# A change to a kernel

A Trainium2 kernel in raw Bass for eight cores. Each change is traced through the code before it is run; then its result is given, and at the end why.

## The inputs

From the reference program:

~~~python
D_MODEL = 1024
BATCH = 1
SEQ = 1024
DEPTH = 1
PLE_DIM = 256
HG_WIDTH = 512
HG_HEADS = 4
HG_DK = HG_WIDTH // HG_HEADS
HG_CHUNK = 64
AT_WIDTH = D_MODEL - HG_WIDTH
AT_HEAD_DIM = 64
AT_Q_HEADS = AT_WIDTH // AT_HEAD_DIM
AT_KV_HEADS = 2
AT_GROUP = AT_Q_HEADS // AT_KV_HEADS
WINDOW = 128
D_FF = 2816
CONV_W = 3
EPS = 1e-6
MASK_VALUE = -1e30
LB_FLOOR = 1e-30
SPLIT_SIZES = [HG_WIDTH, HG_WIDTH, HG_WIDTH, HG_WIDTH, AT_WIDTH,
               AT_KV_HEADS * AT_HEAD_DIM, AT_KV_HEADS * AT_HEAD_DIM]
IN_WIDTH = sum(SPLIT_SIZES)
kernel_name = "hymba_style_hgrn2_swa_sink_convffn_ple"
_drawn_inputs = setup_inputs
def setup_inputs(seed: int = 0) -> dict:
    key = jax.random.key(seed)
    ks = jax.random.split(key, 20)
    f32 = jnp.float32
    nrm = lambda k, shape, s: jax.random.normal(k, shape, f32) * s
    res_scale = (2.0 * DEPTH) ** -0.5
    return {
        "x": nrm(ks[0], (BATCH, SEQ, D_MODEL), 1.0),
        "p": nrm(ks[1], (DEPTH, BATCH, SEQ, PLE_DIM), 1.0),
        "g_mix": 1.0 + nrm(ks[2], (DEPTH, D_MODEL), 0.02),
        "w_in": nrm(ks[3], (DEPTH, D_MODEL, IN_WIDTH), D_MODEL ** -0.5),
        "lb_logits": nrm(ks[4], (DEPTH, HG_WIDTH), 0.1),
        "hg_norm_g": 1.0 + nrm(ks[5], (DEPTH, HG_WIDTH), 0.02),
        "attn_sinks": nrm(ks[6], (DEPTH, AT_Q_HEADS), 0.5),
        "w_out": nrm(ks[7], (DEPTH, D_MODEL, D_MODEL), D_MODEL ** -0.5 * res_scale),
        "g_ffn": 1.0 + nrm(ks[8], (DEPTH, D_MODEL), 0.02),
        "w_up": nrm(ks[9], (DEPTH, D_MODEL, 2 * D_FF), D_MODEL ** -0.5),
        "conv_w": nrm(ks[10], (DEPTH, CONV_W, D_FF), CONV_W ** -0.5),
        "conv_b": nrm(ks[11], (DEPTH, D_FF), 0.01),
        "w_down": nrm(ks[12], (DEPTH, D_FF, D_MODEL), D_FF ** -0.5 * res_scale),
        "g_ple": 1.0 + nrm(ks[13], (DEPTH, D_MODEL), 0.02),
        "w_ple_gate": nrm(ks[14], (DEPTH, D_MODEL, D_MODEL), D_MODEL ** -0.5),
        "w_ple_up": nrm(ks[15], (DEPTH, PLE_DIM, D_MODEL), PLE_DIM ** -0.5 * res_scale),
        "g_final": 1.0 + nrm(ks[16], (D_MODEL,), 0.02),
    }
def setup_inputs(seed=0):
    import zlib
    import numpy as np
    out = dict(_drawn_inputs(seed))
    spreads = {}
    factors = {'g_mix': 8.0,
     'hg_norm_g': 28.605,
     'attn_sinks': 200.0,
     'g_ffn': 5.658,
     'conv_b': 33.57,
     'g_ple': 200.0,
     'g_final': 23.358,
     'w_ple_gate': 9.067}
    for name, (base, spread) in spreads.items():
        noise = np.random.default_rng([zlib.crc32(name.encode()), seed]).standard_normal(out[name].shape)
        drawn = base * np.exp(spread * noise) if base else spread * noise
        out[name] = __import__('jax').numpy.asarray(drawn.astype(out[name].dtype))
    for name, factor in factors.items():
        out[name] = (out[name] * factor).astype(out[name].dtype)
    return out
~~~

## The kernel

This version passes the check below. Parts that the changes do not touch are left out, as marked.

~~~python
from contextlib import ExitStack
import numpy as np
import concourse.bass as bass
import concourse.mybir as mybir
F32 = mybir.dt.float32
F32R = mybir.dt.float32r
BF16 = mybir.dt.bfloat16
U16 = mybir.dt.uint16
ALU = mybir.AluOpType
ACT = mybir.ActivationFunctionType
AX = mybir.AxisListType
NCORES = 8
P = 128
S = 1024
D = 1024
OWN = S // NCORES
HALO = 2
OH = OWN + HALO
KEYS = OWN + P + 2
KT = D // P
NT = S // P
HH = 4
HW = HH * P
QH, KVH, DH = 8, 2, 64
GR = QH // KVH
F = 2816
FT = F // P
PD = 256
PK = PD // P
EPS = 1e-6
MASK_VALUE = -1e30
LB_FLOOR = 1e-30
LEVELS = 7
HALF = 512
G_MIX, G_FFN, G_PLE = 0, KT, 2 * KT
CONV_W = 3 * KT
CONV_B = CONV_W + 3 * FT
LB = CONV_B + FT
HGG = LB + HH
NVEC = 128
NGAIN = KT
UNIT = 1024
SLOTS = 11
EXTRA = 3
SPLIT_SLOTS = 4
DOWN_SLOTS = 6
GT_FROM, GT_EVERY = 2, 2
UP_LEAD = 4
GATE_LEAD = 3
EARLY_DOWN = 4
LAST_DOWN = FT - 4
WARM = 12
# ... lines 53 to 67 left out
def gate_tile(i):
    n, odd = divmod(i - GT_FROM, GT_EVERY)
    return n if not odd and 0 <= n < KT else None
UNITS = unit_order()
AT = {u: i for i, u in enumerate(UNITS)}
EXTRA_FROM = AT[("U", 0)]
def places():
    place, turn, before, last = [], [], [], {}
# ... lines 76 to 87 left out
PLACE, TURN, BEFORE = places()
SPLIT = {u: i for i, u in enumerate([u for u in UNITS if u[0] in "VKZE"] + [("D", i) for i in range(FT)])}
WHOLE = {u: i for i, u in enumerate(u for u in UNITS if u[0] in "QAGOUW")}
def trunk_kernel(nc, srcs, first_d, vecs_d, masks_d, level_mask_d, sink_d, sink_halo_d, pT_d, g_final_d, v_last_d, out_d):
    ctx = ExitStack()
    with ctx:
        def sb(scope, name, shape, dt=F32):
            return scope.enter_context(nc.sbuf_tensor(name, shape, dt))
        def sem(name):
            return ctx.enter_context(nc.semaphore(name))
        ident = sb(ctx, "ident", [P, P])
        ident_b = sb(ctx, "ident_b", [P, P], BF16)
# ... lines 100 to 103 left out
        masks_b = sb(ctx, "masks_b", [P, 2 * P + P + 1], BF16)
# ... lines 105 to 148 left out
        with ExitStack() as scope:
            R = sb(scope, "R", [P, S])
# ... lines 151 to 197 left out
                aq_halo = sb(inner, "aq_halo", [P, GR * HALO])
# ... lines 199 to 201 left out
                hmax = sb(inner, "hmax", [8, 3, KVH])
# ... lines 203 to 218 left out
            probs_halo = sb(scope, "probs_halo", [8, KVH, P + 1])
# ... lines 220 to 226 left out
        akT = sb(ctx, "akT", [P, KEYS])
# ... lines 228 to 230 left out
        B = [ctx.enter_context(nc.psum_tensor(f"B{n}", [P, HALF], F32)) for n in range(8)]
        FIRST = (("V", 0), ("x", 0))
        LATER_TILES = NT - 2
        X_PIECES = (range(6, 8), range(3, 6), range(0, 3))
        first = ring[:, LATER_TILES * P:UNIT + NGAIN + UNIT // 2]
        gain = ring[:, UNIT:UNIT + NGAIN]
        eps_col = stats[:, 14:15]
        def piece(kind, n):
            if kind == "V":
                return slice(UNIT // 2, UNIT) if n else slice(0, UNIT // 2)
            return slice(P * X_PIECES[n][0], P * X_PIECES[n][-1] + P)
        slot_in = [sem(f"slot_in{n}") for n in range(SLOTS + EXTRA)]
        names = """first_in second_in first_u_hi first_u_lo first_w_hi first_w_lo vecs_in masks_in sink_in p_in gain_in setup lb_step lb_exp masks_ready
            x_kept squared sq_step u_hi u_lo w_hi w_lo early_down_in gate_w_in gate_w_hi gate_w_lo split_used whole_used
            v_done v_out_act v_out_dve consts_ready sum_hi_ready sum_lo_ready spread root_ready half_ready rstd_step rstd_ready
            keys_out av_turned av_out z_ready sig f_ready k_ready own_kept kd_ready kd_turned
            kd_out state_done state_out v_last_out v_last_in rank_one state_last
            zq_ready sig_q q_ready masked q_level k_level total_ready att_zero level_product picked
            aq_out halo_out scored halo_scored max_step max_ready halo_max exped halo_exped sink_exped halo_sink_exped
            den_step normed normed_act halo_normed probs_turned halo_turned probsT_act probsT_dve halo_probsT
            attended y_att
            zg_ready sig_g o_ready o_out o_squared o_summed o_root o_step o_normed y_hg
            p_hi p_lo embed_out h1_ready u2_ready sq2_ready sq2_step h1_summed mean2 rstd2 diag2 spread2 R2_ready
            a_ready conv_step conv_sig g_ready h1_turned h1_kept g_hi_ready g_lo_ready down_done
            h2_ready h2_squared h2_sum h2_mean h2_rstd u3_turned u3_hi u3_lo gate_done gate_sig ple_ready ple_added
            fin_squared fin_sum gained fin_mean fin_rstd fin_act fin_dve stored""".split()
        s = {n: sem(n) for n in names}
        def slot(unit):
            if unit[0] == "D" and unit[1] < EARLY_DOWN:
                return wd_early[:, unit[1], :]
            at = PLACE[AT[unit]] * UNIT
            if at >= SLOTS * UNIT:
                return ring_extra[:, PLACE[AT[unit]] - SLOTS, :]
            at += NGAIN if at else 0
            return ring[:, at:at + UNIT]
        def arrived(eng, unit):
            if unit not in AT:
                eng.wait_ge(s["early_down_in"], 16 * EARLY_DOWN)
                return
            if unit in FIRST:
                eng.wait_ge(s["first_in"], 16)
            if unit == ("x", 0):
                eng.wait_ge(s["second_in"], 16)
            eng.wait_ge(slot_in[PLACE[AT[unit]]], 16 * TURN[AT[unit]])
        def freed(eng, unit):
            kind, n = unit
            if kind == "x":
                eng.wait_ge(s["u_lo"], n + 1)
                eng.wait_ge(s["squared"], n + 1)
                eng.wait_ge(s["x_kept"], n + 1)
            elif unit in SPLIT:
                eng.wait_ge(s["w_lo"], SPLIT[unit] + 1)
            else:
                eng.wait_ge(s["whole_used"], WHOLE[unit] + 1)
        def early_down(sp, ns):
            for n in ns:
                sp.dma_start(slot(("D", n)), srcs["D"][n]).then_inc(s["early_down_in"], 16)
        def gate_weights(sp, ns):
            for n in ns:
                sp.dma_start(gt_raw[:, n, :], srcs["T"][n]).then_inc(s["gate_w_in"], 16)
        def turned(k):
            return B[(6, 7, 3, 0)[k // 2]][:, P * (k % 2):P * (k % 2) + P]
        def parts(unit):
            if unit[0] == "D" and unit[1] % DOWN_SLOTS >= SPLIT_SLOTS:
                return ((down4_hi[:, :], down4_lo[:, :]), (down5_hi[:, :], down5_lo[:, :]))[unit[1] % DOWN_SLOTS - SPLIT_SLOTS]
            if unit[0] == "D":
                return sp_hi[:, unit[1] % DOWN_SLOTS, :], sp_lo[:, unit[1] % DOWN_SLOTS, :]
            return sp_hi[:, SPLIT[unit] % SPLIT_SLOTS, :], sp_lo[:, SPLIT[unit] % SPLIT_SLOTS, :]
        def vec(at, n=0):
            return vecs[:, at + n:at + n + 1]
        def halves(n):
            return slice(HALF * n, HALF * n + HALF)
        def pair(n):
            return B[n][:, 0:2 * OH].rearrange("p (a c) -> p a c", a=2)
        def head(j, g):
            return 4 * (j // 2) + 2 * g + j % 2
        def low(t, b):
            return t.rearrange("p (c two r) -> p c two r", two=2, r=b)[:, :, 0, :]
        def high(t, b):
            return t.rearrange("p (c two r) -> p c two r", two=2, r=b)[:, :, 1, :]
        def total(l):
            if l == 0:
                return f_own[:, :, :].rearrange("p a c -> p (a c)")
            at = sum(HW >> m for m in range(1, l))
            return totals[:, at:at + (HW >> l)]
        SCORE_BANK = (1, 0, 6, 7)
        A_BANK, B_BANK = (3, 6, 7), (4, 5, 2)
        OUT_BANK = (6, 7, 4, 5)
        CHUNKS = ((0, 512, 4), (512, 768, 5), (768, 1024, 2))
        STORES = ((0, 640), (640, 1024))
        SETUP_STEPS = 6
        block = ctx.enter_context(nc.Block())
        @block.sync
        def _(sp):
# ... lines 325 to 331 left out
            for i, unit in enumerate(UNITS):
                if unit in FIRST:
                    continue
                if unit == ("K", 0):
                    sp.dma_start(vecs[:, :], vecs_d).then_inc(s["vecs_in"], 16)
                    sp.dma_start(masks[:, :], masks_d).then_inc(s["masks_in"], 16)
                    sp.dma_start(sink[:, :], sink_d.to_broadcast([P, QH])).then_inc(s["sink_in"], 16)
                    sp.dma_start(sink_halo[:, :], sink_halo_d).then_inc(s["sink_in"], 16)
                if unit == ("O", 4):
# ... lines 341 to 434 left out
        def _(act):
            def split_high(unit):
                n = SPLIT[unit]
                arrived(act, unit)
                if unit[0] == "D":
                    act.wait_ge(s["split_used"], SPLIT[("D", max(unit[1] - DOWN_SLOTS + 1, 0))])
                elif n >= SPLIT_SLOTS:
                    act.wait_ge(s["split_used"], n - SPLIT_SLOTS + 1)
                nc.scalar.activation(parts(unit)[0], slot(unit), ACT.Copy).then_inc(s["w_hi"], 1)
# ... lines 444 to 459 left out
            def scaled_high(k):
                arrived(act, ("x", k))
                nc.scalar.activation(uh[:, k, :], slot(("x", k)), ACT.Identity,
                                     scale=gain[:, k:k + 1]).then_inc(s["u_hi"], 1)
            def square(k):
                if k > 2:
                    act.wait_ge(s["sq_step"], k - 2)
                nc.scalar.activation(sq[:, k % 2, :] if k else sq_sum[:, :], slot(("x", k)),
                                     ACT.Square).then_inc(s["squared"], 1)
# ... lines 469 to 481 left out
            act.wait_ge(s["lb_step"], 2)
            nc.scalar.activation(lbv[:, 2, :], lbv[:, 1, :], ACT.Exp).then_inc(s["lb_exp"], 1)
            split_high(("K", 0))
            split_high(("K", 1))
# ... lines 486 to 507 left out
            def gates(a):
                act.wait_ge(s["z_ready"], 2 * a + 2)
                if a:
                    act.wait_ge(s["kd_ready"], a)
                    act.wait_ge(s["own_kept"], a)
                nc.scalar.activation(Fg[:, :], Zg[:, :], ACT.Sigmoid).then_inc(s["sig"], 1)
                nc.scalar.activation(Kg[:, :], Zg[:, :], ACT.Sigmoid, scale=-1.0).then_inc(s["sig"], 1)
            def decayed_keys_out(a):
                act.wait_ge(s["kd_turned"], a + 1)
                if a:
                    act.wait_ge(s["state_done"], a)
                nc.scalar.activation(kd_tok[:, 0:HALF], B[0][:, :], ACT.Copy)
                nc.scalar.activation(kd_tok[:, HALF:(NT - 1) * P], B[1][:, 0:(NT - 1) * P - HALF],
                                     ACT.Copy).then_inc(s["kd_out"], 1)
# ... lines 522 to 529 left out
            act.wait_ge(s["v_last_out"], 16)
            act.dma_start(kv_last[:, :], v_last_d.to_broadcast([P, HW])).then_inc(s["v_last_in"], 16)
            for n in range(2):
                act.wait_ge(s["zq_ready"], n + 1)
                nc.scalar.activation(sgq[:, 2 * n:2 * n + 2, :], zq[:, 2 * n:2 * n + 2, :],
                                     ACT.Sigmoid).then_inc(s["sig_q"], 1)
            decayed_keys_out(HH - 1)
            act.wait_ge(s["state_done"], HH)
# ... lines 538 to 542 left out
                kv = nc.scalar.activation(kv_last[:, c], kv_last[:, c], ACT.Copy, scale=fk_last[:, 1, a:a + 1])
            kv.then_inc(s["rank_one"], 1)
            act.wait_ge(s["p_in"], 16)
            nc.scalar.activation(pT_hi[:, :, :], pT[:, :, :], ACT.Copy).then_inc(s["p_hi"], 1)
            for n in range(PK):
                split_high(("E", n))
            for h in range(QH):
                if h % 4 == 0:
                    act.wait_ge(s["max_ready"], h // 4 + 1)
                nc.scalar.activation(probs[:, h, :], probs[:, h, :], ACT.Exp,
                                     bias=smax[:, 2, h:h + 1], scale=DH ** -0.5,
                                     accum_out=sden[:, 0, h:h + 1]).then_inc(s["exped"], 1)
            nc.scalar.activation(sden[:, 2, :], sden[:, 1, :], ACT.Exp).then_inc(s["sink_exped"], 1)
            act.wait_ge(s["halo_max"], 1)
            for g in range(KVH):
                nc.scalar.activation(probs_halo[:, g, :], B[3][0:8, (P + 1) * g:(P + 1) * g + P + 1], ACT.Exp,
                                     bias=hmax[:, 2, g:g + 1], scale=DH ** -0.5,
                                     accum_out=hden[:, 0, g:g + 1]).then_inc(s["halo_exped"], 1)
            nc.scalar.activation(hden[:, 2, :], hden[:, 1, :], ACT.Exp).then_inc(s["halo_sink_exped"], 1)
            act.wait_ge(s["den_step"], 2)
            for h in range(4):
                nc.scalar.activation(probs[:, h, :], probs[:, h, :], ACT.Copy,
                                     scale=sden[:, 4, h:h + 1]).then_inc(s["normed_act"], 1)
            for n in range(2):
                act.wait_ge(s["o_ready"], n + 1)
                nc.scalar.activation(osq[:, 2 * n:2 * n + 2, :], pair(4 + n), ACT.Square).then_inc(s["o_squared"], 1)
                nc.scalar.activation(o_sb[:, 2 * n:2 * n + 2, :], pair(4 + n), ACT.Copy).then_inc(s["o_out"], 1)
            for j in range(0, GR, 2):
                act.wait_ge(s["probs_turned"], j + 1)
                nc.scalar.activation(probsT[:, 2 * j:2 * j + 2, 0:2 * P],
                                     B[SCORE_BANK[j]][:, :].rearrange("p (a c) -> p a c", a=2), ACT.Copy).then_inc(s["probsT_act"], 1)
# ... lines 574 to 593 left out
            for half in range(2):
                nc.scalar.activation(embed[:, halves(half)], B[half][:, :], ACT.Copy).then_inc(s["embed_out"], 1)
            act.dma_start(g_final[:, :], g_final_d.to_broadcast([P, D])).then_inc(s["gain_in"], 16)
            for n in range(KT):
                act.wait_ge(s["h1_ready"], n + 1)
# ... lines 599 to 606 left out
            def gate_high(n):
                act.wait_ge(s["gate_w_in"], 16 * KT)
                act.wait_ge(s["w_lo"], SPLIT[("D", min(n, EARLY_DOWN - 1))] + 1)
                nc.scalar.activation(gt_hi[:, n, :], gt_raw[:, n, :], ACT.Copy).then_inc(s["gate_w_hi"], 1)
# ... lines 611 to 633 left out
            def gate_factor(n):
                a, b, bank = CHUNKS[n]
                act.wait_ge(s["gate_done"], n + 1)
                nc.scalar.activation(gated[:, a:b], B[bank][:, 0:b - a], ACT.Sigmoid,
                                     scale=stats[:, 8:9]).then_inc(s["gate_sig"], 1)
            def final_square(n):
                a, b, _ = CHUNKS[n]
                act.wait_ge(s["ple_added"], n + 1)
                nc.scalar.activation(gated[:, a:b], h2[:, a:b], ACT.Square, scale=D ** -0.5,
                                     accum_out=stats[:, 4 + n:5 + n]).then_inc(s["fin_squared"], 1)
# ... lines 644 to 655 left out
        def _(pe):
# ... lines 657 to 696 left out
            pe.wait_ge(s["v_out_dve"], 2)
            def project(unit, dst, cols, within=None):
                n = SPLIT[unit]
                wh, wl = parts(unit)
# ... lines 701 to 710 left out
            def spread_sums():
                pe.wait_ge(s["consts_ready"], 2)
                pe.wait_ge(s["sum_lo_ready"], 1)
                for half in range(2):
                    nc.tensor.matmul(B[2 + half][:, :], mean_r[:, :], sum_hi[:, halves(half)], start=True, stop=False)
                    nc.tensor.matmul(B[2 + half][:, :], mean_r[:, :], sum_lo[:, halves(half)], start=False,
                                     stop=True).then_inc(s["spread"], 1)
            for n in range(2):
                project(("K", n), [B[n][:, 0:KEYS]], [slice(0, KEYS)],
                        spread_sums if n else None).then_inc(s["split_used"], 1)
            def forget(a, within=None):
                n = 4 + 2 * (a % 2)
                if a >= 2:
                    pe.wait_ge(s["z_ready"], 2 * a - 2)
                else:
                    pe.wait_ge(s["v_out_act"], n // 2 + 1)
                    pe.wait_ge(s["v_out_dve"], n // 2 + 1)
                project(("Z", a), [B[n][:, :], B[n + 1][:, :]], [halves(0), halves(1)],
                        within).then_inc(s["split_used"], 1)
            def turn_decayed_keys(a):
                pe.wait_ge(s["kd_ready"], a + 1)
                if a:
                    pe.wait_ge(s["kd_out"], a)
                else:
                    pe.wait_ge(s["keys_out"], 2)
                for t in range(NT - 1):
                    tr = nc.tensor.transpose(B[t // 4][:, P * (t % 4):P * (t % 4) + P],
                                             Zg[:, P * (t + 1):P * (t + 2)], ident[:, :])
                tr.then_inc(s["kd_turned"], 1)
            def state(a):
                pe.wait_ge(s["kd_out"], a + 1)
                for t in range(NT - 1):
                    mm = nc.tensor.matmul(B[2][:, P * a:P * a + P], kd_tok[:, P * t:P * t + P],
                                          v_tok[:, t + 1, P * a:P * a + P], start=(t == 0), stop=(t == NT - 2))
                mm.then_inc(s["state_done"], 1)
# ... lines 746 to 751 left out
            for a in range(1, HH):
                forget(a, None if a < 2 else lambda: state(a - 2))
                turn_decayed_keys(a - 1)
            def whole(unit, dst, rhs, ks=range(KT)):
                arrived(pe, unit)
                w = slot(unit)
                for k in ks:
                    mm = nc.tensor.matmul(dst, w[:, P * k:P * k + P], rhs(k), start=(k == 0), stop=(k == KT - 1))
                if k == KT - 1:
                    mm.then_inc(s["whole_used"], 1)
            def own(k):
                return u_own[:, k, :]
# ... lines 764 to 770 left out
            pe.wait_ge(s["z_ready"], 2 * HH)
            def attention_queries(n):
                whole(("A", n), pair(6 + n // 2)[:, n % 2, :], own)
            def score_pair(j):
                pe.wait_ge(s["aq_out"], j + 1)
                if j == 0:
                    pe.wait_ge(s["masks_ready"], 1)
                    pe.wait_ge(s["setup"], SETUP_STEPS)
                    pe.wait_ge(s["kd_out"], HH)
                for i in range(2):
                    for n in (2 * j, 2 * j + 1):
                        g = n % KVH
                        rows = slice(DH * g, DH * g + DH)
                        mm = nc.tensor.matmul(B[SCORE_BANK[n]][:, 2 * P * i:2 * P * i + 2 * P],
                                              aqT[rows, 2 * j + i, 0:P], akT[rows, 0:2 * P], start=(i == 0), stop=(i == 1))
                        if i:
                            mm.then_inc(s["scored"], 1)
            def halo_score(g):
                pe.wait_ge(s["halo_out"], 1)
                pe.wait_ge(s["av_out"], 1)
                if g:
                    pe.wait_ge(s["halo_scored"], g)
                rows = slice(DH * g, DH * g + DH)
                dst = B[3][0:8, (P + 1) * g:(P + 1) * g + P + 1]
                nc.tensor.matmul(dst, aq_halo[rows, :], akT[rows, P:2 * P + 1], start=True, stop=False)
                mm = nc.tensor.matmul(dst, ident_b[0:8, 0:8], masks_b[0:8, 2 * P:3 * P + 1], start=False, stop=True)
                mm.then_inc(s["halo_scored"], 1)
            def level(l):
                bank = 4 + (l + 1) % 2
                if l < 0:
                    pe.wait_ge(s["q_ready"], 2)
                    pe.wait_ge(s["own_kept"], HH)
                else:
                    pe.wait_ge(s["q_level"], l + 1)
                    if l:
                        pe.wait_ge(s["k_level"], l)
                        pe.wait_ge(s["picked"], l)
                for a in range(HH):
                    if l < 0:
                        mm = nc.tensor.matmul(B[bank][:, P * a:P * a + P], k_own[:, a, :], q_all[:, a, 0:P],
                                              start=True, stop=True)
                    elif l == LEVELS - 1:
                        half = slice(P // 2, P)
                        mm = nc.tensor.matmul(B[bank][half, 64 * a:64 * a + 64], k_own[:, a, half], Ql[:, a, 0:P // 2],
                                              start=True, stop=True)
                    else:
                        b = 1 << l
                        mm = nc.tensor.matmul(B[bank][:, 64 * a:64 * a + 64].rearrange("p (c r) -> p c r", r=b),
                                              k_own[:, a, :], low(Ql[:, a, 0:P], b), start=True, stop=True)
                mm.then_inc(s["level_product"], 1)
            def output_gate(n, ks=range(KT)):
                if n == 0:
                    pe.wait_ge(s["state_out"], 1)
                whole(("G", n), B[2][:, OH * n:OH * n + OH] if n < 3 else B[3][:, 0:OH], own, ks)
            def turn_probs(j):
                pe.wait_ge(s["normed_act" if j < 2 else "normed"], 2 * j + 2 if j < 2 else 1)
                for i in range(2):
                    for t in range(2):
                        tr = nc.tensor.transpose(B[SCORE_BANK[j]][:, P * (2 * i + t):P * (2 * i + t) + P],
                                                 probs[:, 2 * j + i, P * t:P * t + P], ident[:, :])
                tr.then_inc(s["probs_turned"], 1)
            def recurrence_out():
                pe.wait_ge(s["picked"], LEVELS + 1)
                pe.wait_ge(s["q_level"], LEVELS + 1)
                pe.wait_ge(s["state_last"], 1)
                for a in range(HH):
                    c = slice(P * a, P * a + P)
                    dst = pair(4 + a // 2)[:, a % 2, :]
                    nc.tensor.matmul(dst[:, 0:P + 1], S1[:, c], Ql[:, a, 0:P + 1], start=True, stop=False)
                    nc.tensor.matmul(dst[:, 0:P], v_tok[:, 0, c], attT[:, c], start=False, stop=True)
                    mm = nc.tensor.matmul(dst[:, P + 1:OH], S2[:, c], q_all[:, a, P + 1:OH], start=True, stop=True)
                    if a % 2:
                        mm.then_inc(s["o_ready"], 1)
            def sum_squares(n):
                pe.wait_ge(s["o_out"], n + 1)
                nc.tensor.matmul(pair(4 + n), ones[:, :], osq[:, 2 * n:2 * n + 2, :], start=True,
                                 stop=True).then_inc(s["o_summed"], 1)
            attention_queries(0)
            level(-1)
            state(HH - 1)
            level(0)
            attention_queries(1)
            level(1)
            attention_queries(2)
            level(2)
            score_pair(0)
            level(3)
            attention_queries(3)
            level(4)
            score_pair(1)
            level(5)
            halo_score(0)
            output_gate(0)
            level(6)
            halo_score(1)
            output_gate(1)
            recurrence_out()
            output_gate(2)
            pe.wait_ge(s["halo_normed"], 1)
            for g in range(KVH):
                nc.tensor.transpose(B[3][:, 400 + 8 * g:408 + 8 * g], probs_halo[:, g, 0:P], ident[0:8, 0:8])
                tr = nc.tensor.transpose(B[3][0:1, 416 + 8 * g:424 + 8 * g], probs_halo[:, g, P:P + 1], ident[0:8, 0:8])
            tr.then_inc(s["halo_turned"], 1)
            for j in range(GR):
                turn_probs(j)
            sum_squares(0)
            sum_squares(1)
            pe.wait_ge(s["probsT_act"], 1)
            pe.wait_ge(s["probsT_dve"], 1)
            pe.wait_ge(s["p_lo"], 1)
            for k in range(PK):
                n = SPLIT[("E", k)]
                wh, wl = parts(("E", k))
# ... lines 884 to 889 left out
                mm.then_inc(s["split_used"], 1)
            for n in range(2):
                if n == 0:
                    pe.wait_ge(s["probsT_act"], 2)
                    pe.wait_ge(s["probsT_dve"], 2)
                    pe.wait_ge(s["halo_probsT"], 1)
                for i in range(2):
                    for g in range(KVH):
                        rows = slice(DH * g, DH * g + DH)
                        nc.tensor.matmul(pair(6 + n)[rows, i, :], av_tok[:, 1, rows],
                                         probsT[:, head(2 * n + i, g), P:2 * P + HALO], start=(i == 0), stop=False)
                    for g in range(KVH):
                        rows = slice(DH * g, DH * g + DH)
                        nc.tensor.matmul(pair(6 + n)[rows, i, 0:P], av_tok[:, 0, rows],
                                         probsT[:, head(2 * n + i, g), 0:P], start=False, stop=False)
                for g in range(KVH):
                    rows = slice(DH * g, DH * g + DH)
                    mm = nc.tensor.matmul(pair(6 + n)[rows, :, P:OH], av_last[:, rows],
                                          probsT_last[:, g, 4 * n:4 * n + 4].rearrange("p (i t) -> p i t", t=HALO),
                                          start=False, stop=True)
                mm.then_inc(s["attended"], 1)
            output_gate(HH - 1)
            def out_part(n, ks):
                for k in ks:
                    mm = nc.tensor.matmul(B[OUT_BANK[n % 4]][:, 0:OH], slot(("O", n))[:, P * k:P * k + P], yT[:, k, :],
                                          start=(k == HH), stop=(k == HH - 1))
                return mm
            def attention_part(n):
                arrived(pe, ("O", n))
                if n >= 2:
                    pe.wait_ge(s["o_step"], 3 * (n - 2) + 2)
                out_part(n, range(HH, KT))
# ... lines 922 to 948 left out
            def up_b(i):
                unit = ("W", i)
                if i >= 3:
                    pe.wait_ge(s["g_ready"], i - 2)
                elif i == 2:
                    pe.wait_ge(s["R2_ready"], 1)
                else:
                    pe.wait_ge(s["h1_ready"], KT)
                whole(unit, B[B_BANK[i % 3]][:, 0:P], lambda k: u2[:, k, 0:P])
            def turn_h1():
                pe.wait_ge(s["embed_out"], 2)
                for n in range(KT):
                    tr = nc.tensor.transpose(B[n // 4][:, P * (n % 4):P * (n % 4) + P], h1[:, n, 0:P], ident[:, :])
                    if n % 4 == 3:
                        tr.then_inc(s["h1_turned"], 1)
# ... lines 964 to 982 left out
            nc.tensor.matmul(B[2][0:HALO, 1:2], sq2[:, 0, P:OH], ones[:, 0:1], start=True,
                             stop=True).then_inc(s["h1_summed"], 1)
            up_a(1)
            up_b(0)
            pe.wait_ge(s["diag2"], 1)
            nc.tensor.matmul(B[2][:, 0:P], ones[:, :], dg2[:, 0:P], start=True, stop=True)
            nc.tensor.matmul(B[2][:, P:OH], ones[0:HALO, :], dg2[0:HALO, P:OH], start=True,
                             stop=True).then_inc(s["spread2"], 1)
            up_b(1)
            turn_h1()
# ... lines 993 to 1003 left out
            def turn_h2(n):
                if n == 0:
                    pe.wait_ge(s["g_ready"], FT)
                pe.wait_ge(s["h2_ready"], n + 1)
                for k in (2 * n, 2 * n + 1):
                    tr = nc.tensor.transpose(turned(k), h2[:, P * k:P * k + P], ident[:, :])
                tr.then_inc(s["u3_turned"], 1)
# ... lines 1011 to 1016 left out
            def gate(n, ks):
                a, b, bank = CHUNKS[n]
                dst = B[bank][:, 0:b - a]
                for k in ks:
                    pe.wait_ge(s["u3_lo"], k + 1)
                    pe.wait_ge(s["gate_w_lo"], k + 1)
                    nc.tensor.matmul(dst, uh3[:, k, :], gt_hi[:, k, a:b], start=(k == 0), stop=False)
                    nc.tensor.matmul(dst, ul3[:, k, :], gt_hi[:, k, a:b], start=False, stop=False)
                    mm = nc.tensor.matmul(dst, uh3[:, k, :], gt_lo[:, k, a:b], start=False, stop=(k == KT - 1))
                if k == KT - 1:
                    mm.then_inc(s["gate_done"], 1)
# ... lines 1028 to 1035 left out
        def _(dve):
            def split_low(unit):
                n = SPLIT[unit]
                dve.wait_ge(s["w_hi"], n + 1)
                hi, lo = parts(unit)
                nc.vector.tensor_tensor(lo, slot(unit), hi.bitcast(F32), ALU.subtract).then_inc(s["w_lo"], 1)
            def first_low(kind, n):
                c = piece(kind, n)
                if kind == "V":
                    dve.wait_ge(s["w_hi" if n else "first_w_hi"], 1)
                    nc.vector.tensor_tensor(sp_lo[:, 0, c], slot(("V", 0))[:, c], sp_hi[:, 0, c].bitcast(F32),
                                            ALU.subtract).then_inc(s["w_lo" if n else "first_w_lo"], 1)
                else:
                    dve.wait_ge(s["u_hi" if n else "first_u_hi"], max(n, 1))
                    nc.vector.scalar_tensor_tensor(out=ul[:, 0, c], in0=slot(("x", 0))[:, c], scalar=gain[:, 0:1],
                                                   in1=uh[:, 0, c].bitcast(F32), op0=ALU.mult,
                                                   op1=ALU.subtract).then_inc(s["u_lo" if n == 2 else "first_u_lo"], 1)
# ... lines 1053 to 1144 left out
            def over_heads(heads):
                return R[:, 0:OH].unsqueeze(1).to_broadcast([P, heads, OH])
            for n in range(2):
                c = slice(2 * n, 2 * n + 2)
                dve.wait_ge(s["whole_used"], WHOLE[("Q", 2 * n + 1)] + 1)
                nc.vector.tensor_tensor(zq[:, c, :], pair(4 + n), over_heads(2), ALU.mult).then_inc(s["zq_ready"], 1)
            for n in range(2):
                c = slice(2 * n, 2 * n + 2)
                dve.wait_ge(s["sig_q"], n + 1)
                nc.vector.tensor_tensor(q_all[:, c, :], zq[:, c, :], sgq[:, c, :], ALU.mult).then_inc(s["q_ready"], 1)
            dve.wait_ge(s["q_ready"], 2)
            dve.wait_ge(s["own_kept"], HH)
            nc.vector.tensor_copy(Ql[:, :, P:P + 1], q_all[:, :, P:P + 1])
            nc.vector.tensor_tensor(Ql[:, :, 0:P], q_all[:, :, 0:P], f_own[:, :, :],
                                    ALU.mult).then_inc(s["q_level"], 1)
            def attention_queries_out(n):
                dve.wait_ge(s["whole_used"], WHOLE[("A", 2 * n + 1)] + 1)
                nc.vector.tensor_tensor(aqT[:, 2 * n:2 * n + 2, :], pair(6 + n), over_heads(2),
                                        ALU.mult).then_inc(s["aq_out"], 1)
            def halo_queries():
                dve.wait_ge(s["aq_out"], 2)
                nc.vector.tensor_copy(aq_halo[:, :].rearrange("p (j t) -> p j t", t=HALO),
                                      aqT[:, :, P:OH]).then_inc(s["halo_out"], 1)
            def last_state():
                dve.wait_ge(s["state_out"], 1)
                dve.wait_ge(s["rank_one"], 1)
                for a in range(HH):
                    c = slice(P * a, P * a + P)
                    st = nc.vector.scalar_tensor_tensor(out=S1[:, c], in0=S2[:, c], scalar=fk_last[:, 0, a:a + 1],
                                                        in1=kv_last[:, c], op0=ALU.mult, op1=ALU.add)
                st.then_inc(s["state_last"], 1)
            def block_totals(l):
                if l:
                    dve.wait_ge(s["total_ready"], l)
                t = total(l).rearrange("p (c two) -> p c two", two=2)
                nc.vector.tensor_tensor(total(l + 1), t[:, :, 0], t[:, :, 1], ALU.mult).then_inc(s["total_ready"], 1)
            def next_level(l):
                b = 1 << l
                dve.wait_ge(s["level_product"], l + 2)
                dve.wait_ge(s["q_level"], l + 1)
                if l:
                    dve.wait_ge(s["total_ready"], l)
                later = Ql[:, :, 0:P].rearrange("p a (c two r) -> p a c two r", two=2, r=b)[:, :, :, 0, :]
                block_total = total(l).rearrange("p (a c two) -> p a c two", a=HH, two=2)[:, :, :, 1]
                nc.vector.tensor_tensor(later, later, block_total.unsqueeze(3).to_broadcast([P, HH, P // (2 * b), b]),
                                        ALU.mult).then_inc(s["q_level"], 1)
            def pick(l):
                dve.wait_ge(s["level_product"], l + 2)
                bank = B[4 + (l + 1) % 2]
                if l < 0:
                    dve.wait_ge(s["att_zero"], 1)
                    dve.wait_ge(s["masks_in"], 32)
                    nc.vector.copy_predicated(attT[:, :].rearrange("p (a t) -> p a t", t=P),
                                              ident_b[:, :].bitcast(U16).unsqueeze(1).to_broadcast([P, HH, P]),
                                              bank[:, :].rearrange("p (a t) -> p a t", t=P)).then_inc(s["picked"], 1)
                    return
                b = 1 << l
                dve.wait_ge(s["picked"], l + 1)
                nc.vector.copy_predicated(low(attT[:, :], b),
                                          level_mask[:, 128 * l:128 * l + 128].bitcast(U16).rearrange("p (c r) -> p c r", r=b),
                                          bank[:, 0:256].rearrange("p (c r) -> p c r", r=b)).then_inc(s["picked"], 1)
            def masked(j):
                dve.wait_ge(s["scored"], j + 1)
                nc.vector.tensor_tensor(probs[:, KVH * j:KVH * j + KVH, :],
                                        B[SCORE_BANK[j]][:, :].rearrange("p (g k) -> p g k", g=KVH),
                                        masks_b[:, 0:2 * P].unsqueeze(1).to_broadcast([P, KVH, 2 * P]),
                                        ALU.add).then_inc(s["masked"], 1)
            def row_max(j):
                dve.wait_ge(s["masked"], j + 1)
                nc.vector.tensor_reduce(smax[:, 0, KVH * j:KVH * j + KVH], probs[:, KVH * j:KVH * j + KVH, :], AX.X,
                                        ALU.max).then_inc(s["max_step"], 1)
            def max_out(m, den, sinks, before, done):
                dve.wait_ge(s["max_step"], before)
                nc.vector.scalar_tensor_tensor(out=m[:, 1, :], in0=m[:, 0, :], scalar=DH ** -0.5, in1=sinks,
                                               op0=ALU.mult, op1=ALU.max).then_inc(s["max_step"], 1)
                dve.wait_ge(s["max_step"], before + 1)
                nc.vector.tensor_tensor(den, sinks, m[:, 1, :], ALU.subtract)
                nc.vector.tensor_scalar(m[:, 2, :], m[:, 1, :], -1.0, None, ALU.mult).then_inc(s[done], 1)
            def half_max_out(n):
                c = slice(4 * n, 4 * n + 4)
                max_out(smax[:, :, c], sden[:, 1, c], sink[:, c], 3 * n + 2, "max_ready")
            block_totals(0)
            pick(-1)
            block_totals(1)
            for l in range(2, LEVELS - 1):
                block_totals(l)
            next_level(0)
            pick(0)
            attention_queries_out(0)
            next_level(1)
            pick(1)
            next_level(2)
            pick(2)
            masked(0)
            masked(1)
            next_level(3)
            pick(3)
            row_max(0)
            attention_queries_out(1)
            halo_queries()
            next_level(4)
            pick(4)
            row_max(1)
            dve.wait_ge(s["sink_in"], 32)
            half_max_out(0)
            masked(2)
            masked(3)
            row_max(2)
            row_max(3)
            next_level(5)
            half_max_out(1)
            pick(5)
            last_state()
            next_level(6)
            pick(6)
            dve.wait_ge(s["halo_scored"], KVH)
            nc.vector.tensor_reduce(hmax[:, 0, :], B[3][0:8, 0:2 * (P + 1)].rearrange("p (g k) -> p g k", g=KVH), AX.X,
                                    ALU.max).then_inc(s["max_step"], 1)
            max_out(hmax, hden[:, 1, :], sink_halo[:, :], GR + 3, "halo_max")
            def denominators(den, before):
                nc.vector.tensor_tensor(den[:, 3, :], den[:, 0, :], den[:, 2, :], ALU.add).then_inc(s["den_step"], 1)
                dve.wait_ge(s["den_step"], before + 1)
                nc.vector.reciprocal(den[:, 4, :], den[:, 3, :]).then_inc(s["den_step"], 1)
                dve.wait_ge(s["den_step"], before + 2)
            dve.wait_ge(s["exped"], QH)
            dve.wait_ge(s["sink_exped"], 1)
            denominators(sden, 0)
            nc.vector.tensor_tensor(probs[:, 4:8, :], probs[:, 4:8, :],
                                    sden[:, 4, 4:8].unsqueeze(2).to_broadcast([P, 4, 2 * P]),
                                    ALU.mult).then_inc(s["normed"], 1)
            dve.wait_ge(s["halo_exped"], 2)
            dve.wait_ge(s["halo_sink_exped"], 1)
            denominators(hden, 2)
# ... lines 1278 to 1280 left out
            def gate_scaled(n):
                c = slice(0, 3) if n == 0 else slice(3, HH)
                src = B[2][:, 0:3 * OH].rearrange("p (a c) -> p a c", c=OH) if n == 0 else B[3][:, 0:OH].unsqueeze(1)
                dve.wait_ge(s["whole_used"], WHOLE[("G", HH - 1 if n else HH - 2)] + 1)
                nc.vector.tensor_tensor(zg[:, c, :], src, over_heads(1 if n else 3), ALU.mult).then_inc(s["zg_ready"], 1)
# ... lines 1286 to 1296 left out
            for n in range(2):
# ... lines 1298 to 1301 left out
                nc.vector.scalar_tensor_tensor(out=osq[:, c, :], in0=pair(4 + n), scalar=P * EPS, in1=osq[:, c, :],
                                               op0=ALU.add, op1=ALU.mult).then_inc(s["o_step"], 1)
                dve.wait_ge(s["o_step"], 3 * n + 2)
                nc.vector.scalar_tensor_tensor(out=o_inv[:, c, :], in0=osq[:, c, :], scalar=-3.0 * P, in1=o_inv[:, c, :],
                                               op0=ALU.add, op1=ALU.mult).then_inc(s["o_step"], 1)
            dve.wait_ge(s["o_step"], 6)
            dve.wait_ge(s["o_normed"], 1)
# ... lines 1309 to 1320 left out
            for n in range(KT):
                dve.wait_ge(s["whole_used"], WHOLE[("O", n)] + 1)
                nc.vector.tensor_tensor(h1[:, n, :], B[OUT_BANK[n % 4]][:, 0:OH], x_own[:, n, :],
                                        ALU.add).then_inc(s["h1_ready"], 1)
            nc.vector.memset(col2[:, 1:2], 1.0).then_inc(s["mean2"], 1)
            dve.wait_ge(s["h1_summed"], 1)
            dve.wait_ge(s["mean2"], 1)
            nc.vector.tensor_scalar(col2[:, 0:1], B[2][:, 0:1], 1.0 / D, EPS, ALU.mult, ALU.add)
            nc.vector.tensor_scalar(col2[0:HALO, 1:2], B[2][0:HALO, 1:2], 1.0 / D, EPS, ALU.mult,
                                    ALU.add).then_inc(s["mean2"], 1)
            dve.wait_ge(s["rstd2"], 1)
            nc.vector.tensor_scalar(dg2[:, 0:P], ident[:, :], col2[:, 0:1], None, ALU.mult)
# ... lines 1333 to 1373 left out
            def h2_part(n):
                c = slice(2 * P * n, 2 * P * n + 2 * P)
                at = 2 * P * (n % 2)
                dve.wait_ge(s["down_done"], n // 2 + 1)
                nc.vector.scalar_tensor_tensor(out=h2[:, c], in0=B[n // 2][:, at:at + 2 * P], scalar=col2[:, 0:1], in1=h2[:, c],
                                               op0=ALU.mult, op1=ALU.add).then_inc(s["h2_ready"], 1)
            def u3_low(k):
                dve.wait_ge(s["u3_hi"], 2 * (k // 2) + 2)
                nc.vector.scalar_tensor_tensor(out=ul3[:, k, :], in0=turned(k), scalar=vec(G_PLE, k),
                                               in1=uh3[:, k, :].bitcast(F32), op0=ALU.mult,
                                               op1=ALU.subtract).then_inc(s["u3_lo"], 1)
# ... lines 1385 to 1396 left out
            def gate_applied(n):
                a, b, _ = CHUNKS[n]
                dve.wait_ge(s["gate_sig"], n + 1)
                nc.vector.tensor_tensor(gated[:, a:b], gated[:, a:b], embed[:, a:b], ALU.mult).then_inc(s["ple_ready"], 1)
                dve.wait_ge(s["ple_ready"], n + 1)
                nc.vector.tensor_tensor(h2[:, a:b], h2[:, a:b], gated[:, a:b], ALU.add).then_inc(s["ple_added"], 1)
            def gained(n):
                a, b, _ = CHUNKS[n]
                dve.wait_ge(s["ple_added"], n + 1)
                nc.vector.tensor_tensor(embed[:, a:b], h2[:, a:b], g_final[:, a:b], ALU.mult).then_inc(s["gained"], 1)
# ... lines 1407 to 1426 left out
def level_picks():
    key, picks = np.arange(P)[:, None], []
    for l in range(LEVELS):
        b = 1 << l
        block = np.tile(np.repeat(np.arange(64 // b), b), HH)[None, :]
        picks.append((key >= 2 * b * block + b) & (key < 2 * b * block + 2 * b))
    return np.where(np.concatenate(picks, 1), 0x3F80, 0).astype(np.uint16).view(np.float32)
def tiles_of_columns(w):
    d, n = w.shape
    return np.ascontiguousarray(w.reshape(d // P, P, n // P, P).transpose(2, 1, 0, 3)).reshape(n // P, P, d)
def columns(v):
    return v.reshape(-1, P).T
def kernel(x, p, g_mix, w_in, lb_logits, hg_norm_g, attn_sinks, w_out, g_ffn, w_up, conv_w, conv_b, w_down, g_ple,
# ... lines 1440 to 1448 left out
    at = 4 * HW
# ... lines 1450 to 1468 left out
    for core in range(NCORES):
# ... lines 1470 to 1483 left out
    def dram(name):
        a = in_maps[0][name]
        return nc.dram_tensor(f"{name}_in", a.shape, F32, kind="ExternalInput").ap()
    srcs = {name: dram(f"w_{name}") for name in ["x", *shared]}
    out = nc.dram_tensor("out", (P, D), F32, kind="ExternalOutput").ap()
    v_last = nc.dram_tensor("v_last", (1, HW), F32, kind="Internal").ap()
# ... lines 1490 to 1494 left out
~~~

## The check

Each version is built for the chip and then run in the instruction-level simulator with its race detector on. The run must end, and the outputs must be finite and agree with the reference within bounds. A version can fail by a data race, a semaphore race, a deadlock, NaN or inf, wrong values, a read of memory that it has not written, or a refusal by the build. The simulator fills memory that was never written with NaN and refuses most reads of bytes that still belong to an earlier tile.

## Change 1, to the kernel above

~~~diff
--- before.py
+++ after.py
@@ -245,7 +245,7 @@
             v_done v_out_act v_out_dve consts_ready sum_hi_ready sum_lo_ready spread root_ready half_ready rstd_step rstd_ready
             keys_out av_turned av_out z_ready sig f_ready k_ready own_kept kd_ready kd_turned
             kd_out state_done state_out v_last_out v_last_in rank_one state_last
-            zq_ready sig_q q_ready masked q_level k_level total_ready att_zero level_product picked
+            zq_ready sig_q q_ready masked halo_masked q_level k_level total_ready att_zero level_product picked
             aq_out halo_out scored halo_scored max_step max_ready halo_max exped halo_exped sink_exped halo_sink_exped
             den_step normed normed_act halo_normed probs_turned halo_turned probsT_act probsT_dve halo_probsT
             attended y_att
@@ -555,7 +555,7 @@
             nc.scalar.activation(sden[:, 2, :], sden[:, 1, :], ACT.Exp).then_inc(s["sink_exped"], 1)
             act.wait_ge(s["halo_max"], 1)
             for g in range(KVH):
-                nc.scalar.activation(probs_halo[:, g, :], B[3][0:8, (P + 1) * g:(P + 1) * g + P + 1], ACT.Exp,
+                nc.scalar.activation(probs_halo[:, g, :], probs_halo[:, g, :], ACT.Exp,
                                      bias=hmax[:, 2, g:g + 1], scale=DH ** -0.5,
                                      accum_out=hden[:, 0, g:g + 1]).then_inc(s["halo_exped"], 1)
             nc.scalar.activation(hden[:, 2, :], hden[:, 1, :], ACT.Exp).then_inc(s["halo_sink_exped"], 1)
@@ -785,15 +785,13 @@
                                               aqT[rows, 2 * j + i, 0:P], akT[rows, 0:2 * P], start=(i == 0), stop=(i == 1))
                         if i:
                             mm.then_inc(s["scored"], 1)
-            def halo_score(g):
+            def halo_scores():
                 pe.wait_ge(s["halo_out"], 1)
                 pe.wait_ge(s["av_out"], 1)
-                if g:
-                    pe.wait_ge(s["halo_scored"], g)
-                rows = slice(DH * g, DH * g + DH)
-                dst = B[3][0:8, (P + 1) * g:(P + 1) * g + P + 1]
-                nc.tensor.matmul(dst, aq_halo[rows, :], akT[rows, P:2 * P + 1], start=True, stop=False)
-                mm = nc.tensor.matmul(dst, ident_b[0:8, 0:8], masks_b[0:8, 2 * P:3 * P + 1], start=False, stop=True)
+                for g in range(KVH):
+                    rows = slice(DH * g, DH * g + DH)
+                    mm = nc.tensor.matmul(B[3][0:8, (P + 1) * g:(P + 1) * g + P + 1], aq_halo[rows, :],
+                                          akT[rows, P:2 * P + 1], start=(g == 0), stop=(g == KVH - 1))
                 mm.then_inc(s["halo_scored"], 1)
             def level(l):
                 bank = 4 + (l + 1) % 2
@@ -853,19 +851,18 @@
             level(1)
             attention_queries(2)
             level(2)
+            attention_queries(3)
+            level(3)
+            output_gate(0)
+            level(4)
             score_pair(0)
-            level(3)
-            attention_queries(3)
-            level(4)
             score_pair(1)
+            halo_scores()
             level(5)
-            halo_score(0)
-            output_gate(0)
+            output_gate(1)
             level(6)
-            halo_score(1)
-            output_gate(1)
+            output_gate(2)
             recurrence_out()
-            output_gate(2)
             pe.wait_ge(s["halo_normed"], 1)
             for g in range(KVH):
                 nc.tensor.transpose(B[3][:, 400 + 8 * g:408 + 8 * g], probs_halo[:, g, 0:P], ident[0:8, 0:8])
@@ -902,6 +899,7 @@
                         rows = slice(DH * g, DH * g + DH)
                         nc.tensor.matmul(pair(6 + n)[rows, i, 0:P], av_tok[:, 0, rows],
                                          probsT[:, head(2 * n + i, g), 0:P], start=False, stop=False)
+            for n in range(2):
                 for g in range(KVH):
                     rows = slice(DH * g, DH * g + DH)
                     mm = nc.tensor.matmul(pair(6 + n)[rows, :, P:OH], av_last[:, rows],
@@ -1235,31 +1233,34 @@
             pick(1)
             next_level(2)
             pick(2)
+            attention_queries_out(1)
+            halo_queries()
+            next_level(3)
+            pick(3)
+            last_state()
+            next_level(4)
+            pick(4)
             masked(0)
             masked(1)
-            next_level(3)
-            pick(3)
             row_max(0)
-            attention_queries_out(1)
-            halo_queries()
-            next_level(4)
-            pick(4)
             row_max(1)
+            next_level(5)
+            pick(5)
             dve.wait_ge(s["sink_in"], 32)
             half_max_out(0)
             masked(2)
             masked(3)
             row_max(2)
             row_max(3)
-            next_level(5)
+            dve.wait_ge(s["halo_scored"], 1)
+            nc.vector.tensor_tensor(probs_halo[:, :, :], B[3][0:8, 0:KVH * (P + 1)].rearrange("p (g k) -> p g k", g=KVH),
+                                    masks_b[0:8, 2 * P:3 * P + 1].unsqueeze(1).to_broadcast([8, KVH, P + 1]),
+                                    ALU.add).then_inc(s["halo_masked"], 1)
             half_max_out(1)
-            pick(5)
-            last_state()
             next_level(6)
             pick(6)
-            dve.wait_ge(s["halo_scored"], KVH)
-            nc.vector.tensor_reduce(hmax[:, 0, :], B[3][0:8, 0:2 * (P + 1)].rearrange("p (g k) -> p g k", g=KVH), AX.X,
-                                    ALU.max).then_inc(s["max_step"], 1)
+            dve.wait_ge(s["halo_masked"], 1)
+            nc.vector.tensor_reduce(hmax[:, 0, :], probs_halo[:, :, :], AX.X, ALU.max).then_inc(s["max_step"], 1)
             max_out(hmax, hden[:, 1, :], sink_halo[:, :], GR + 3, "halo_max")
             def denominators(den, before):
                 nc.vector.tensor_tensor(den[:, 3, :], den[:, 0, :], den[:, 2, :], ALU.add).then_inc(s["den_step"], 1)
~~~

### Trace

1. Hunks, in order.
 - Names: new semaphore `halo_masked`.
 - ACT: the halo `Exp` reads `probs_halo` in place, no longer B[3].
 - PE: `halo_score(g)` becomes `halo_scores()`. It drops the mask matmul and `pe.wait_ge(s["halo_scored"], g)`, shares one start/stop over two column ranges of B[3], and increments once.
 - PE schedule: A3, G0 and G1 move relative to the levels, and G2 moves ahead of `recurrence_out`; both score pairs and the halo scores follow level 4.
 - PE attention: the `av_last` matmuls get their own loop over n.
 - DVE: `masked`, `row_max`, `last_state` and the halo queries move. A masked add writes `probs_halo`, and `hmax` reduces from it.

2. Do the counts behind `whole_used` still hold? PE issues A0, A1, A2, A3, G0, G1, G2, then G3, the same relative order as before. `WHOLE` follows `UNITS`, which did not change. `unit_order` is left out, so slot timing for the earlier G0 cannot be traced. The relative order of whole units is intact.

3. Can PE and DVE wait on each other?
 - First trips: level 0 needs q_level 1. `next_level(0)` needs level_product 2, which levels -1 and 0 give. `attention_queries_out(0)` needs A1, issued before level 1.
 - Middle: level 2 needs q_level 3 and picked 2. A3 follows it, so `attention_queries_out(1)` after `pick(2)` can finish. Level 3 needs q_level 4 (from `next_level(2)`) and picked 3 (picks -1, 0, 1). Level 4 needs q_level 5, from `next_level(3)`.
 - Then score pair 0 needs aq_out 1, pair 1 needs aq_out 2, and the halo scores need halo_out. All of these were issued before DVE reaches `masked(0)`.
 - Last: level 5 needs q_level 6 and picked 5, both before `masked(0)`. Level 6 needs q_level 7 from `next_level(5)`, and picked 6 from `pick(4)`. `recurrence_out` needs picked 8 and q_level 8, after `pick(6)`.
 - `last_state` waits on state_out and rank_one. Rank_one follows `act.wait_ge(s["state_done"], HH)`, which `state(HH - 1)` satisfies early. The printed waits form no cycle. The `k_level` producer is left out.

4. Does `max_step` match its constants? Row maxima 0 and 1 give 2, and `half_max_out(0)` takes 2 and makes 3. Row maxima 2 and 3 give 5, and `half_max_out(1)` takes 5 and makes 6. The halo reduce makes 7, and `GR + 3` is 7. The counts agree.

5. Are the banks free at the moved places? A0/A1 write B[6] and A2/A3 write B[7]. Score pair 1 writes banks 6 and 7 after aq_out 2, so both reads are over. Score pair 0 writes 1 and 0 after `pe.wait_ge(s["kd_out"], HH)`. G0 to G2 write B[2] after `state_out`. Levels alternate 4 and 5, guarded by `pe.wait_ge(s["picked"], l)`. These close.

6. Is the new masked add legal and fed? It has one PSUM input, B[3][0:8, 0:258], and one SBUF input, `masks_b[0:8, 256:385]`, 129 columns of a 385-column tensor. The output is [8, 2, 129] fp32. All start at partition 0. The mask bytes are ordered by `pe.wait_ge(s["masks_ready"], 1)` in pair 0, ahead of `halo_scored` on PE. The reduce waits `halo_masked` 1. ACT waits `halo_max`, which follows the reduce through max_step 7. Only one increment feeds each of `halo_scored` and `halo_masked`, and both waiters ask for 1.

7. Does writing `probs_halo` earlier overlay a live buffer? It is allocated in `scope`, below lines naming `inner`. Lines 203 to 218 are left out, so its address cannot be formed. No finding.

8. Does the shared start in `halo_scores` lose a group? g = 0 has `start=True, stop=False` and writes columns 0:129 on partitions 0 to 7. It clears the bits of B[3] in quadrant 0. g = 1 has `start=False` and writes columns 129:258. The Trainium skill's page on PSUM says a matmul without the first flag overwrites where the bit is clear. Columns 129:258 were cleared by g = 0 and not set, so they are overwritten. The sums are right if the two matmuls run one after the other.

9. Are they ordered, though? For g = 0, `rows` is 0:64, so `aq_halo[rows, :]` and `akT[rows, ...]` start at partition 0. For g = 1 they start at 64. K is 64 and M is 8 in both, so these are row tiles 0 and 64 of one tiling mode. Both outputs are B[3][0:8, ...], one bank and one quadrant, 8 fp32 columns of the array and 129 PSUM columns. No instruction and no wait stands between them.

10. Does queue order on TensorE cover that? The TensorE page says matmuls start and complete in program order, but that tiles of distinct row groups run concurrently, with starts about 4 ns apart. The PSUM page says different row tiles may not access one bank at the same time, that software must order them, and that two such writes of one mode into one bank × quadrant raise the collision at four or more columns. So program order does not keep them apart; they overlap in time.

11. Did another line guard this? Before, `if g: pe.wait_ge(s["halo_scored"], g)` held g = 1 until g = 0's group had completed, and level 6 lay between as well. Both are gone. The only increment is now on g = 1. `score_pair` confirms the layout rule: its two row groups go to two banks, `SCORE_BANK[n]`.

12. A counter-check: the earlier `halo_score(1)` ran rows 64:128 and then `ident_b[0:8, 0:8]` into B[3] with no wait. Those have K = 64 and K = 8, thus different tile sizes, and the measured collision is for row tiles of one mode. The old code therefore does not show that a same-mode pair is accepted. It does leave some doubt about how strictly the detector looks at TensorE pairs.

13. Remaining places. In attention, `attended` still increments once per n, and the groups of banks 6 and 7 stay separate, so the split loop is harmless. The halo transposes into B[3] wait `halo_normed`, after the DVE read. `last_state` reads S2 and `kv_last` behind their waits.

14. Weighing: counts, waits, operands and accumulate flags close. The open fault is the pair of row tiles 0 and 64 writing B[3], quadrant 0, back to back. It is present on every schedule, since the two matmuls are neighbours in `halo_scores`. The forecast is a PSUM bank conflict there, reported as a race. The remaining chance of a pass lies in the detector leaving same-engine pairs alone.

Verdict before the run: it fails with a data race (chance of passing: 30 in 100).

### Result

The version failed with a data race.

~~~text
PsumBankConflict: PSUM bank conflict (core 0): PE WRITE(B3) and the earlier PE WRITE(B3) both use PSUM bank 3, partitions 0-31, and nothing orders them: the earlier instruction is PE instruction #612 and engine PE is only synchronized with PE instructions through #591. PSUM collision: two Tensor Engine matmuls from different row tiles (stationary operands at SBUF partitions 0 and 64, tiling mode 64x32) write the same PSUM bank quadrant (partitions 0-7 and 0-7) without ordering. The PE array runs different row tiles of one tiling mode concurrently; on trn2 this is NRT error 1004 (PSUM_COLLISION) at 4 or more fp32 columns per matmul and silently wrong sums at 1-2 columns.
Prior Instruction I-1602 :  PE Matmult wait:S[av_out]>=1 out=[dt.float32@B3_set:[[512, 8], [1, 129]]] in=[dt.float32@akT_set+128:[[258, 64], [1, 129]], dt.float32@aq_halo_set:[[8, 64], [1, 8]]] start_tensor_calc=True stop_tensor_calc=False tile_size=(64, 32) tile_position=(0, 0) 
Current Instruction I-1603 :  PE Matmult out=[dt.float32@B3_set+129:[[512, 8], [1, 129]]] in=[dt.float32@akT_set+16640:[[258, 64], [1, 129]], dt.float32@aq_halo_set+512:[[8, 64], [1, 8]]] start_tensor_calc=False stop_tensor_calc=True tile_size=(64, 32) tile_position=(64, 0)  update:S[halo_scored]++1
~~~

## Trying a fix

Steps 9 to 11 found this fault: #612 (I-1602) and I-1603 are the g = 0 and g = 1 matmuls, row tiles 0 and 64 in B3, partitions 0-31. The repair needs a completion wait between them, and DVE must then count both increments of `halo_scored`.

~~~diff
--- before.py
+++ after.py
@@ -791,7 +791,9 @@
                 for g in range(KVH):
                     rows = slice(DH * g, DH * g + DH)
+                    if g:
+                        pe.wait_ge(s["halo_scored"], g)
                     mm = nc.tensor.matmul(B[3][0:8, (P + 1) * g:(P + 1) * g + P + 1], aq_halo[rows, :],
                                           akT[rows, P:2 * P + 1], start=(g == 0), stop=(g == KVH - 1))
-                mm.then_inc(s["halo_scored"], 1)
+                    mm.then_inc(s["halo_scored"], 1)
             def level(l):
                 bank = 4 + (l + 1) % 2
@@ -1253,5 +1255,5 @@
             row_max(2)
             row_max(3)
-            dve.wait_ge(s["halo_scored"], 1)
+            dve.wait_ge(s["halo_scored"], KVH)
             nc.vector.tensor_tensor(probs_halo[:, :, :], B[3][0:8, 0:KVH * (P + 1)].rearrange("p (g k) -> p g k", g=KVH),
                                     masks_b[0:8, 2 * P:3 * P + 1].unsqueeze(1).to_broadcast([8, KVH, P + 1]),
~~~

The g = 0 matmul raises `halo_scored` to 1 on completion and PE waits for it, so the two row tiles no longer overlap. The g = 1 matmul makes 2, which DVE awaits before reading B[3]. No cycle arises, since PE waits only on its own earlier matmul. `score_pair` keeps its row tiles in separate banks. The main remaining risk is the earlier write of `probs_halo`, whose placement is left out, and the slot timing of G0. Chance of passing: 85 in 100.

The patched version passed the check.

The run passed, so the added wait and both counts of `halo_scored` hold in the simulator; the patched version was not run on a chip. The patch cures the fault. It gives up only the overlap of the two halo matmuls and keeps the masked add and the new schedule. It also shows no race at `probs_halo` and no deadlock at the earlier G0, the risks that the forecast left open on left-out lines.

## Why change 1 failed

The deciding rule comes from the message, and the Trainium skill's page on PSUM states it too: row tiles of one mode may not write one bank × quadrant at the same time, and software must order them. Before the change, the wait on `halo_scored` for g = 1, met by the increment of g = 0, did so.

A chip would be harmed: the page measured error 1004 at four or more columns, and each matmul here writes 129.

The trace in hindsight. Steps 9 to 11 decided it and hold.

Step 12's doubt about TensorE pairs is settled: the detector does report them. Its remark on K = 64 and K = 8 agrees with the message's words "of one tiling mode".

Step 7 stayed open on left-out lines, and step 2 could not trace slot timing through `unit_order`; the patched version keeps both the masked add and the early G0 and ran clean in the simulator.

To carry over. When two matmuls in different row tiles of one tiling mode write the same PSUM bank and quadrant, check that the second is issued only after a wait that covers the completion of the first or an explicit drain, or give them different banks or quadrants; TensorE program order alone does not keep their writes apart.
